# A change to a kernel

A Trainium2 kernel in raw Bass. Each change is traced through the code before it is run; then its result is given, and at the end why.

## The inputs

From the reference program:

~~~python
D_MODEL = 1024
BATCH = 1
SEQ = 256
DEPTH = 2
CHUNK = 64
Q_BLOCK = 128
NORM_EPS = 1e-6
NEG_INF = -1e30
N_EVEN = (DEPTH + 1) // 2
N_ODD = DEPTH // 2
RWKV_HEAD_DIM = 64
RWKV_WIDTH = D_MODEL // 2
RWKV_HEADS = RWKV_WIDTH // RWKV_HEAD_DIM
DECAY_LORA = 64
ICLR_LORA = 64
GATE_LORA = 160
RWKV_GN_EPS = 1e-5 * RWKV_HEAD_DIM
RWKV_SPLITS = (RWKV_WIDTH, 2 * RWKV_WIDTH, 3 * RWKV_WIDTH,
               3 * RWKV_WIDTH + DECAY_LORA, 3 * RWKV_WIDTH + DECAY_LORA + ICLR_LORA)
RWKV_COLS = 3 * RWKV_WIDTH + DECAY_LORA + ICLR_LORA + GATE_LORA
S5_WIDTH = D_MODEL - RWKV_WIDTH
S5_GROUP = 16
S5_GROUPS = S5_WIDTH // S5_GROUP
S5_STATE = 64
S5_DT_MIN = 1e-3
S5_DT_MAX = 1e-1
IN_COLS = RWKV_COLS + S5_WIDTH
MIX_WIDTH = RWKV_WIDTH + S5_WIDTH
DIFF_HEAD_DIM = 64
DIFF_V_DIM = 2 * DIFF_HEAD_DIM
DIFF_HEADS = D_MODEL // DIFF_V_DIM
DIFF_WIDTH = DIFF_HEADS * DIFF_V_DIM
MEM_LEN = 256
MEM_HEADS = 4
MEM_HEAD_DIM = D_MODEL // MEM_HEADS
D_FF = 2816
N_EXPERTS = 8
TOP_K = 2
def setup_inputs(seed=0):
    out = dict(first_inputs(seed))
    for name, value in second_inputs(seed + 1).items():
        if name != "x":
            out[name + "_2"] = value
    return out
def setup_inputs(seed=0):
    import zlib
    import numpy as np
    out = dict(_drawn_inputs(seed))
    spreads = {}
    factors = {'norm_xattn': 4.273,
     'norm_mem': 4.042,
     'xa_q_gain': 4.222,
     'xa_k_gain': 3.902,
     'rw_k_k': 8.0,
     's5_lam_re': 64.0,
     's5_b_glu': 2.932,
     'da_lam_q1': 4.105,
     'norm1_g_2': 5.443,
     'q_norm_g_2': 48.912,
     'k_norm_g_2': 44.296,
     'sg_norm_g_2': 64.0,
     'norm2_g_2': 21.605,
     'moe_b_router': 4.763,
     'sg_b_2': 8.0}
    for name, (base, spread) in spreads.items():
        noise = np.random.default_rng([zlib.crc32(name.encode()), seed]).standard_normal(out[name].shape)
        drawn = base * np.exp(spread * noise) if base else spread * noise
        out[name] = jnp.asarray(drawn.astype(out[name].dtype))
    for name, factor in factors.items():
        out[name] = (out[name] * factor).astype(out[name].dtype)
    return out
~~~

## The kernel

This version passes the check below. Parts that the changes do not touch are left out, as marked.

~~~python
import math
from contextlib import ExitStack
import numpy as np
import concourse.bass as bass
# ... lines 5 to 10 stand in the diff
D, S, M, P = 1024, 256, 256, 128
KT = D // P
CH = 256
# ... lines 14 to 18 left out
SP_ = 16
FF, FFE, NE = 2816, 3584, 8
RING, HALVES = 3, 4
# ... lines 22 to 92 left out
    at, out = 0, {}
# ... lines 94 to 98 left out
LAYER_AT, _ = offsets(LAYER_WIDTHS)
SMALL_W = LAYERS_AT + 2 * LAYER_W
def shape_constants():
# ... lines 102 to 106 left out
    row = (pos // 64).astype(f)[:, None] * inv
# ... lines 108 to 110 left out
    turn = np.zeros((P, P), f)
# ... lines 112 to 118 left out
    return {
# ... lines 120 to 125 left out
        "cos": np.cos(ang), "sin": np.sin(ang), "turn": turn,
        "dup": np.concatenate(dup, 1), "dupturn": np.concatenate([x @ turn for x in dup], 1),
# ... lines 128 to 137 stand in the diff
                  "fetch": 0, "half": 0}
        self.loops = []
        self.labels = []
    def enter(self, turn, per):
        self.loops.append((turn, per, dict(self.n)))
    def leave(self, turns):
        _, per, start = self.loops.pop()
        for k, n in self.n.items():
            assert n == start[k] + per.get(k, 0), (k, n - start[k], per)
            self.n[k] = start[k] + turns * per.get(k, 0)
    def value(self, k, offset=0, scale=1):
        v = (self.n[k] + offset) * scale
        for turn, per, _ in self.loops:
# ... lines 151 to 153 left out
    def add(self, k, by=1):
        self.n[k] += by
    def step(self, what):
        self.labels.append(what)
        self.add("meet")
        return self.value("meet", scale=3)
def build(nc, small, const, x_t, mem_t, w, out_t):
    ctx = ExitStack()
    with ctx:
        def sb(name, shape, dtype=F32):
            return ctx.enter_context(nc.sbuf_tensor(name, shape, dtype))
        def sem(name):
            return ctx.enter_context(nc.semaphore(name))
        ring = sb("ring", [P, RING, KT * 288])
        w_hi = sb("w_hi", [P, HALVES, 1024], F32R)
        w_lo = sb("w_lo", [P, HALVES, 1024], F32R)
        x_hi = sb("x_hi", [P, KT, S], F32R)
        x_lo = sb("x_lo", [P, KT, S], F32R)
        act_hi = sb("act_hi", [P, 2, 2, S], F32R)
        act_lo = sb("act_lo", [P, 2, 2, S], F32R)
        small_sb = sb("small_sb", [P, SMALL_W])
        const_sb = sb("const_sb", [P, CONST_W])
        layer_sb = sb("layer_sb", [P, LAYER_W])
        h = sb("h", [P, KT, S])
# ... lines 178 to 184 stand in the diff
            return small_sb[:, at + a:at + (width if b is None else b)]
        def lay(name, a=0, b=None):
            at, width = LAYER_AT[name]
            return layer_sb[:, at + a:at + (width if b is None else b)]
        def cst(name, a=0, b=None):
            at, width = CONST_AT[name]
            return const_sb[:, at + a:at + (width if b is None else b)]
        def slot(i, n=1):
            return arena[:, i:i + n, :].rearrange("p a b -> p (a b)")
        def tiles(ap, n=S):
            return ap.rearrange("p (t n) -> p t n", n=n)
        def flat(t):
            return t[:, :, :].rearrange("p a b -> p (a b)")
        def banks(b, n=1):
            return ps[:, b:b + n, :].rearrange("p a b -> p (a b)")
        def scalars(ap, shape):
            return ap.unsqueeze(2).to_broadcast(shape)
        def repeated(ap, shape):
            return ap.unsqueeze(1).to_broadcast(shape)
# ... lines 204 to 212 left out
        def silu_buf(f):
            return tiles(slot(5)[:, (f % 2) * 512:(f % 2) * 512 + 512])
        def gate_conv(f):
# ... lines 216 to 223 stand in the diff
        shift_tmp = tiles(slot(4, 3))
        R_, K_, V_, G_, A_, LW_, CL_, KK_ = (slot(i) for i in range(8))
# ... lines 226 to 250 left out
        loaded = sem("loaded")
        mem_loaded = sem("mem_loaded")
        arrived = [sem(f"arrived{i}") for i in range(RING)]
        hi_ready = sem("hi_ready")
        lo_ready = sem("lo_ready")
        half_used = sem("half_used")
        chunk_used = sem("chunk_used")
        evacuated = sem("evacuated")
        met = sem("met")
        passed = sem("passed")
        silu_done = sem("silu_done")
# ... lines 262 to 272 stand in the diff
            for turn, per, _ in at.loops:
                assert per.get(key, 0) % RING == 0
# ... lines 275 to 281 left out
        def stream(sp, at, src, width=CH, rows=KT):
            n = at.n["chunk"]
            s_, arr, _ = chunk_place(at)
            if n >= RING:
                sp.wait_ge(chunk_used, at.value("chunk", 1 - RING))
            dst = ring[:, s_, 0:rows * width].rearrange("p (k n) -> p k n", n=width)
            sp.dma_start(dst, src.rearrange("(k p) n -> p k n", p=P)).then_inc(arr, 16)
            at.add("chunk")
# ... lines 290 to 296 left out
        def stream_ff(sp, at, gate, up, down):
            for f in range(FF_STEPS):
                stream(sp, at, gate[:, f * CH:(f + 1) * CH])
                stream(sp, at, up[:, f * CH:(f + 1) * CH])
# ... lines 301 to 338 stand in the diff
            sp.dma_start(small_sb[:, :], small).then_inc(loaded, 16)
# ... lines 340 to 353 left out
            for l in range(2):
                stream_columns(sp, at, w["w_in_2"][l], 0, 2 * D)
                stream_columns(sp, at, w["w_out_2"][l], 0, D)
                up = w["ffn_w_up_2"][l]
# ... lines 358 to 361 left out
        mm = nc.tensor.matmul
        def next_chunk(pe, at, k_tiles=KT, width=CH):
# ... lines 364 to 366 left out
        def used(last, at):
            last.then_inc(chunk_used, 1)
            at.add("chunk")
        def next_half(pe, at, half, width=CH):
            pe.wait_ge(lo_ready, at.value("half", scale=2) + (half + 1))
            i = half_slot(at, half)
            return [w_[:, i, :].rearrange("p (k n) -> p k n", n=width) for w_ in (w_hi, w_lo)]
        def half_done(last, at, half):
            if half == 0:
                last.then_inc(half_used, 1)
# ... lines 377 to 379 left out
        def three(o, lhs, rhs, start=False, stop=False):
            mm(o, lhs[0], rhs[0], start=start, stop=False)
            mm(o, lhs[0], rhs[1], start=False, stop=False)
            return mm(o, lhs[1], rhs[0], start=False, stop=stop)
        def pe_project(pe, at, n, token=False):
            for c in range(n):
                if c >= 4:
                    pe.wait_ge(evacuated, at.value("evac", -3))
                for half in range(2):
                    ws = next_half(pe, at, half)
                    for i in range(2):
                        o = ps[:, c % 4, i * S:(i + 1) * S]
                        cs = slice(i * P, (i + 1) * P)
# ... lines 393 to 425 left out
        def pe_norm(pe, at, sq=mix, table="ones", groups=1, per=KT):
# ... lines 427 to 450 left out
        def ff_steps(eng, at, steps, per_pair, step, looped=True):
# ... lines 452 to 466 left out
        def pe_ff(pe, at, steps, looped=True):
# ... lines 468 to 481 left out
            def down(f):
                pe.wait_ge(act_ready, at.value("act", 1))
                for half in range(2):
                    ws = next_half(pe, at, half, D)
                    for o in range(KT):
                        cs = slice(o * P, (o + 1) * P)
                        last = three(banks(4, 4)[:, o * S:(o + 1) * S], (ws[0][:, 0, cs], ws[1][:, 0, cs]),
                                     (act_hi[:, f % 2, half, :], act_lo[:, f % 2, half, :]))
                    half_done(last, at, half)
                at.add("act")
            def step(f):
                gate_up(f)
                down(f - 1)
            gate_up(0)
            f = ff_steps(pe, at, steps, {"chunk": 6, "half": 6, "act": 2}, step, looped)
# ... lines 497 to 505 left out
        def pe_softmax(pe, at, units, unit=lambda u: u):
# ... lines 507 to 754 left out
        def pe_second_mixer(pe, at):
# ... lines 756 to 763 left out
            for g in range(2):
                cs = slice(g * S, (g + 1) * S)
# ... lines 766 to 772 left out
            pe.wait_ge(met, at.step("turned features, gating products"))
# ... lines 774 to 777 left out
            for qb in range(2):
# ... lines 779 to 792 left out
                pe.drain().then_inc(met, 1)
# ... lines 794 to 820 stand in the diff
            pe_project(pe, at, 6)
            pe_project_raw(pe, at, 288, 288)
# ... lines 823 to 828 left out
            pe_ff(pe, at, FF_STEPS)
            pe_norm(pe, at)
# ... lines 831 to 838 stand in the diff
                pe.wait_ge(met, at.step("the layer's small inputs"))
                pass_loop(pe, at)
# ... lines 841 to 848 left out
        def activate(o, i, func, **kw):
            return nc.scalar.activation(o, i, func, **kw)
        def copy(o, i, **kw):
            return nc.scalar.activation(o, i, ACT.Copy, **kw)
        def evac_one(eng, at, c, copy_out):
            eng.wait_ge(chunk_used, at.value("chunk", 1))
# ... lines 855 to 857 left out
        def evac_raw(act, at, copy_out):
# ... lines 859 to 861 left out
            act.wait_ge(met, at.step("projection copied out"))
            pass_loop(act, at)
        def leave_raw(dve, at):
# ... lines 865 to 867 left out
            dve.wait_ge(met, at.step("projection copied out"))
            pass_loop(dve, at)
        def split_hi(act, at, free=False):
# ... lines 871 to 879 left out
        def split_lo(dve, at):
            s_ = at.n["fetch"] % RING
            for half in range(2):
                i = half_slot(at, half)
                dve.wait_ge(hi_ready, at.value("half", scale=2) + (half + 1))
# ... lines 885 to 888 left out
        def act_project(act, at, n, copy_out=None, ahead=0):
# ... lines 890 to 900 left out
            act.wait_ge(met, at.step("projection copied out"))
            pass_loop(act, at)
        def dve_project(dve, at, n, copy_out=None, ahead=0):
# ... lines 904 to 914 left out
            dve.wait_ge(met, at.step("projection copied out"))
            pass_loop(dve, at)
        def act_root(act, o, i, scale, eps):
# ... lines 918 to 925 stand in the diff
            act.wait_ge(met, at.step("squares"))
            pass_loop(act, at)
            act.drain().then_inc(met, 1)
            act.wait_ge(met, at.step("sums of squares"))
            pass_loop(act, at)
            act_root(act, rstd[:, 0:groups * S], banks(4, 4)[:, 0:groups * S], 1.0 / dim, cst("eps"))
            if more:
                more()
            act.drain().then_inc(met, 1)
            act.wait_ge(met, at.step("roots"))
            pass_loop(act, at)
            act.drain().then_inc(met, 1)
            act.wait_ge(met, at.step("normed"))
            pass_loop(act, at)
        def act_softmax(act, at, scale, units):
# ... lines 941 to 944 left out
            act.wait_ge(met, at.step("scores less their maxima"))
# ... lines 946 to 959 left out
            act.wait_ge(met, at.step("transposes copied out"))
# ... lines 961 to 979 left out
        def act_ff(act, at, steps, convolved=False):
# ... lines 981 to 993 left out
            def step(f):
                split_hi(act, at)
                if not convolved:
                    silu(f - 1)
                split_hi(act, at)
                if convolved:
                    silu(f - 1)
                split_hi(act, at)
            f = ff_steps(act, at, steps, {"chunk": 6, "fetch": 6, "half": 6, "act": 2, "silu": 2}, step, not convolved)
# ... lines 1003 to 1152 left out
        def act_second_mixer(act, at):
# ... lines 1154 to 1164 left out
            act.wait_ge(met, at.step("turned features, gating products"))
# ... lines 1166 to 1169 left out
            for _ in range(2):
# ... lines 1171 to 1173 left out
                pass_loop(act, at)
                act.drain().then_inc(met, 1)
# ... lines 1176 to 1196 stand in the diff
            act_project(act, at, 6, lambda c, b: copy(z12[:, 2 * c:2 * c + 2, :], tiles(b)), 2)
            def lora_in(c, b):
# ... lines 1199 to 1208 left out
            act_ff(act, at, FF_STEPS)
# ... lines 1210 to 1218 stand in the diff
                act.wait_ge(met, at.step("the layer's small inputs"))
# ... lines 1220 to 1225 left out
        def tt(dve, o, a, b, op):
            nc.vector.tensor_tensor(o, a, b, op)
            dve.drain()
        def ts(dve, o, a, s1, s2=None, op0=ALU.mult, op1=None):
            nc.vector.tensor_scalar(o, a, s1, s2, op0, *([op1] if op1 is not None else []))
            dve.drain()
        def stt(dve, o, a, s, b, op0, op1):
            nc.vector.scalar_tensor_tensor(o, a, s, b, op0, op1)
            dve.drain()
        MUL, ADD, SUB = ALU.mult, ALU.add, ALU.subtract
        def split_x(dve):
# ... lines 1237 to 1243 stand in the diff
            nc.vector.tensor_tensor(sq[:, 0:n, :], src[:, 0:n, :], src[:, 0:n, :], MUL)
            if before:
                before()
# ... lines 1247 to 1258 stand in the diff
            pass_loop(dve, at)
            for t in range(n):
# ... lines 1261 to 1267 stand in the diff
                after()
# ... lines 1269 to 1271 left out
        def dve_residual(dve, at, n=4, ahead=0):
            dve_project(dve, at, n, ahead=ahead, copy_out=lambda c, b: nc.vector.tensor_tensor(h[:, 2 * c:2 * c + 2, :], tiles(b),
                                                                  h[:, 2 * c:2 * c + 2, :], ADD))
        def dve_softmax(dve, at, biased=None, lam=None):
# ... lines 1276 to 1286 left out
            dve.wait_ge(met, at.step("scores less their maxima"))
# ... lines 1288 to 1295 left out
            if lam is not None:
                second = total.rearrange("p (a c b) -> p a c b", c=2, b=2)[:, :, 1, :]
# ... lines 1298 to 1339 left out
        def dve_step(dve, at, f, gate=None, taps=None):
            split_lo(dve, at)
            if taps:
                dve_act(dve, at, f - 1, gate, taps, lambda: split_lo(dve, at))
            else:
                dve_act(dve, at, f - 1, gate)
                split_lo(dve, at)
            split_lo(dve, at)
        def dve_act(dve, at, f, gate=None, taps=None, between=None):
# ... lines 1349 to 1370 left out
        def dve_ff_end(dve, at, f, gate=None, taps=None):
            dve_act(dve, at, f, gate, taps)
            split_lo(dve, at)
            at.add("chunk")
            dve.drain().then_inc(met, 1)
            dve.wait_ge(met, at.step("down products"))
            pass_loop(dve, at)
            nc.vector.tensor_tensor(flat(h), banks(4, 4), flat(h), ADD)
            dve.drain().then_inc(met, 1)
            dve.wait_ge(met, at.step("residual"))
            pass_loop(dve, at)
# ... lines 1382 to 1641 left out
        def dve_second_mixer(dve, at):
# ... lines 1643 to 1651 left out
            dve_norm(dve, at, qk, qk, lambda t: lay("gq") if t < 4 else lay("gk"), 5, 1,
                     before=gating_squares, after=gating_normed)
            dve.drain().then_inc(met, 1)
            dve.wait_ge(met, at.step("turned features, gating products"))
# ... lines 1656 to 1674 left out
            for qb in range(2):
# ... lines 1676 to 1682 left out
                    split_x(dve)
                dve.drain().then_inc(met, 1)
# ... lines 1685 to 1731 stand in the diff
            dve_project(dve, at, 6, ahead=2)
# ... lines 1733 to 1739 left out
            f = ff_steps(dve, at, FF_STEPS, {"chunk": 6, "fetch": 6, "half": 6, "act": 2, "silu": 2},
                         lambda f: dve_step(dve, at, f))
            dve_ff_end(dve, at, f)
# ... lines 1743 to 1761 stand in the diff
                dve.drain().then_inc(met, 1)
                dve.wait_ge(met, at.step("the layer's small inputs"))
# ... lines 1764 to 1775 left out
        places = [Place(), Place(), Place()]
# ... lines 1777 to 1788 left out
        for other in places[1:]:
            for n, (a, b) in enumerate(zip(places[0].labels, other.labels)):
# ... lines 1791 to 1798 stand in the diff
    names = list(WIDTHS) + [f"{n}_{l}" for l in range(2) for n in LAYER_WIDTHS]
# ... lines 1800 to 1802 left out
    arrays = {
        "small": np.ascontiguousarray(np.concatenate([packed[n] for n in names], 1)),
        "const": np.concatenate([np.asarray(v, np.float32) for v in shape_constants().values()], 1),
# ... lines 1806 to 1811 stand in the diff
def kernel(**inputs):
# ... lines 1813 to 1821 left out
~~~

## The check

Each version is built for the chip and then run in the instruction-level simulator with its race detector on. The run must end, and the outputs must be finite and agree with the reference within bounds. A version can fail by a data race, a semaphore race, a deadlock, NaN or inf, wrong values, a read of memory that it has not written, or a refusal by the build. The simulator fills memory that was never written with NaN and refuses most reads of bytes that still belong to an earlier tile.

## Change 1, to the kernel above

~~~diff
--- before.py
+++ after.py
@@ -5,6 +5,7 @@
 from concourse import mybir
 F32 = mybir.dt.float32
 F32R = mybir.dt.float32r
+I32 = mybir.dt.int32
 ALU = mybir.AluOpType
 ACT = mybir.ActivationFunctionType
 AX = mybir.AxisListType.X
@@ -128,10 +129,38 @@
         "dist": np.abs(q - k).reshape(P, 2 * S),
         "hidden": np.where(k // 64 <= q // 64, 0.0, -BIG).reshape(P, 2 * S),
         "rev": np.broadcast_to(NE - np.arange(NE), (P, NE)),
+        "earlier": p[:, None] < p[None, :], "places": np.broadcast_to(np.arange(P), (P, P)),
+        "number": np.broadcast_to(np.arange(NE), (P, NE)),
         "eps": np.full((P, 1), 1e-6), "gn_eps": np.full((P, 1), 1e-5 * 64),
     }
 CONST_AT, CONST_W = offsets({n: v.shape[1] for n, v in shape_constants().items()})
-FF_STEPS, MOE_STEPS = FF // CH, NE * FFE // CH
+FF_STEPS = FF // CH
+EXTRA = 3
+SLOTS = NE + EXTRA
+WIDE = 512
+PER_SLOT = FFE // WIDE
+TURNS = SLOTS * PER_SLOT
+PIECES = 6 * TURNS
+RAWS, SPLITS = 4, 4
+def first_piece(g):
+    return 6 * g - 2 if g else 0
+def down_piece(g):
+    return 6 * g + 8 if g < TURNS - 1 else PIECES - 2
+def side_order():
+    out = [("turn", 0, 0), ("gather", 0, 0), ("gather", 0, 1)]
+    for s in range(SLOTS):
+        if s + 1 < SLOTS:
+            out += [("turn", s + 1, 0), ("gather", s + 1, 0), ("gather", s + 1, 1)]
+        if s:
+            out += [("scatter", s - 1, part) for part in range(4)]
+    return out + [("scatter", SLOTS - 1, part) for part in range(4)]
+SIDE_AT = {which: n + 1 for n, which in enumerate(side_order())}
+def expert_pieces(gate, up, down):
+    def columns(m):
+        return m.reshape(NE, 2, 4, P, PER_SLOT, WIDE).transpose(0, 4, 1, 3, 2, 5)
+    rows = down.reshape(NE, PER_SLOT, 2, 2, P, D).transpose(0, 1, 2, 4, 3, 5)
+    parts = [m.reshape(NE, PER_SLOT, 2, P, 2048) for m in (columns(gate), columns(up), rows)]
+    return np.concatenate(parts, 2).reshape(NE * 6 * PER_SLOT * P, 2048)
 class Place:
     def __init__(self):
         self.n = {"meet": 0, "chunk": 0, "evac": 0, "act": 0, "silu": 0, "conv": 0,
@@ -178,7 +207,21 @@
         mix = sb("mix", [P, KT, S])
         rstd = sb("rstd", [P, 2048])
         tiny = sb("tiny", [P, 272])
+        arena_at = nc.sbuf_base
         arena = sb("arena", [P, 18, 1024])
+        def over(name, at, shape, dtype=F32):
+            return nc.alloc_sbuf_tensor_at(name, shape, dtype, offset=arena_at + at)
+        more_hi = over("more_hi", 0, [P, 2, 2048], F32R)
+        more_lo = over("more_lo", 16384, [P, 2, 2048], F32R)
+        more_raw = over("more_raw", 32768, [P, 2048])
+        y_hi = over("y_hi", 40960, [P, D], F32R)
+        y_lo = over("y_lo", 45056, [P, D], F32R)
+        sel = over("sel", 49152, [P, 2, 2, P])
+        sel_t = over("sel_t", 51200, [P, 3, S], F32R)
+        prod = over("prod", 54272, [P, 2, WIDE])
+        silu = over("silu", 58368, [P, 2, WIDE])
+        route = over("route", 62464, [P, 256])
+        extra_expert = over("extra_expert", 63488, [P, 8], I32)
         ps = ctx.enter_context(nc.psum_tensor("ps", [P, 8, 512], F32))
         def sm(name, a=0, b=None):
             at, width = SMALL_AT[name]
@@ -216,8 +259,18 @@
             return tiles(slot(6)[:, (f % 2) * 512:(f % 2) * 512 + 512])
         def up_conv(f):
             return tiles(slot(7)[:, (f % 2) * 512:(f % 2) * 512 + 512])
-        gate_rep = slot(6, 2).rearrange("p (b e n) -> p b e n", b=2, n=P)
-        gate_bc = tiles(slot(8, 2))
+        x_tok = rstd[:, :].rearrange("p (b n) -> p b n", b=2)
+        rank_col = route[:, 0:2 * SLOTS].rearrange("p (b s) -> p b s", b=2)
+        gate_col = route[:, 32:32 + 2 * SLOTS].rearrange("p (b s) -> p b s", b=2)
+        gate_row = route[:, 64:67]
+        def raw_piece(n):
+            r = n % RAWS
+            return ring[:, r, 0:2048] if r < RING else more_raw[:, :]
+        def split_piece(n):
+            b = n % SPLITS
+            if b < 2:
+                return [t[:, 2 * b:2 * b + 2, :].rearrange("p a n -> p (a n)") for t in (w_hi, w_lo)]
+            return [t[:, b - 2, :] for t in (more_hi, more_lo)]
         def by64(ap):
             return ap.rearrange("p (j n) -> p j n", n=C)
         z12, zg = tiles(slot(0, 3)), tiles(slot(3)[:, 0:3 * S])
@@ -262,11 +315,28 @@
         conv_done = sem("conv_done")
         act_ready = sem("act_ready")
         result_ready = sem("result_ready")
+        arena_free = sem("arena_free")
+        slots_known = sem("slots_known")
+        piece_arrived = [sem(f"piece_arrived{i}") for i in range(RAWS)]
+        piece_hi = sem("piece_hi")
+        piece_lo = sem("piece_lo")
+        piece_used = sem("piece_used")
+        gate_silu = sem("gate_silu")
+        prod_done = sem("prod_done")
+        turned = sem("turned")
+        turned_hi = sem("turned_hi")
+        turned_lo = sem("turned_lo")
+        y_high = sem("y_high")
+        y_out = sem("y_out")
+        sel_built = sem("sel_built")
+        side_done = sem("side_done")
+        side_high = sem("side_high")
+        side_free = sem("side_free")
         stored = sem("stored")
         def pass_loop(eng, at):
             if at.loops:
                 eng.sem_inc(passed, 1)
-        SECOND = 14 + 16 + 3 * FF_STEPS + 16 + 16 + 3 * MOE_STEPS
+        SECOND = 14 + 16 + 3 * FF_STEPS + 16 + 16
         def chunk_place(at, key="chunk"):
             n = at.n[key]
             value = 16 * (n // RING + 1)
@@ -301,38 +371,34 @@
                 if f:
                     stream(sp, at, down[(f - 1) * CH:f * CH, :], D, 2)
             stream(sp, at, down[(FF_STEPS - 1) * CH:FF_STEPS * CH, :], D, 2)
-        EXPERT_PAIRS = FFE // CH // 2
-        def expert_loops(eng, at, per_pair, body, last=EXPERT_PAIRS):
-            parts = ((0, 1, 1, EXPERT_PAIRS), (1, NE - 1, 0, EXPERT_PAIRS), (NE - 1, NE, 0, last))
-            for e0, e1, j0, j1 in parts:
-                n = j1 - j0
-                with eng.Fori(e0, e1) as e:
-                    turn = e - e0 if e0 else e
-                    at.enter(turn, {k: n * v for k, v in per_pair.items()})
-                    with eng.Fori(j0, j1) as j:
-                        at.enter(j - j0 if j0 else j, per_pair)
-                        body(e, j)
-                        at.leave(n)
-                    at.leave(e1 - e0)
         def stream_moe(sp, at):
-            gate, up = w["moe_w_gate"][0], w["moe_w_up"][0]
-            down = w["moe_w_down"][0].rearrange("e f d -> (e f) d")
-            def gate_up(e, f):
-                for m in (gate, up):
-                    src = m[bass.ds(e, 1), :, bass.ds(f * CH, CH)]
-                    stream(sp, at, src.rearrange("e k n -> (e k) n"))
-            def down_rows(row):
-                stream(sp, at, down[bass.ds(row, CH), :], D, 2)
-            def pair(e, j):
-                gate_up(e, j * 2)
-                down_rows(e * FFE + j * (2 * CH) + -CH)
-                gate_up(e, j * 2 + 1)
-                down_rows(e * FFE + j * (2 * CH))
-            gate_up(0, 0)
-            gate_up(0, 1)
-            down_rows(0)
-            expert_loops(sp, at, {"chunk": 6}, pair)
-            down_rows(NE * FFE - CH)
+            moe = w["moe"].rearrange("(e c p) n -> e c p n", c=6 * PER_SLOT, p=P)
+            known = None
+            def piece(n, g, part):
+                e, f = divmod(g, PER_SLOT)
+                r = n % RAWS
+                if n >= RAWS:
+                    sp.wait_ge(piece_lo, n - RAWS + 1)
+                if n == RING:
+                    sp.wait_ge(arena_free, 1)
+                c = 6 * f + part
+                src = moe[e, c, :, :] if e < NE else moe[bass.ds(known[e - NE], 1), c, :, :].rearrange(
+                    "e p n -> (e p) n")
+                sp.dma_start(raw_piece(n), src).then_inc(piece_arrived[r], 16)
+            sp.wait_ge(chunk_used, at.n["chunk"])
+            for g in range(TURNS):
+                if g == NE * PER_SLOT:
+                    sp.wait_ge(slots_known, 1)
+                    known = [sp.value_load(extra_expert[0:1, i:i + 1], min_val=0, max_val=NE - 1)
+                             for i in range(EXTRA)]
+                for part in range(4):
+                    piece(first_piece(g) + part, g, part)
+                if g:
+                    for part in range(2):
+                        piece(down_piece(g - 1) + part, g - 1, 4 + part)
+            for part in range(2):
+                piece(down_piece(TURNS - 1) + part, TURNS - 1, 4 + part)
+            sp.wait_ge(piece_lo, PIECES)
         def sync_program(sp):
             at = Place()
             sp.dma_start(const_sb[:, :], const).then_inc(loaded, 16)
@@ -794,27 +860,127 @@
                 pe.wait_ge(met, at.step("attention output"))
                 pass_loop(pe, at)
             pe_project(pe, at, 4)
-        def pe_moe_gates(pe, at):
+        def pe_moe(pe, at):
+            pe.sem_inc(arena_free, 1)
             for b in range(2):
                 for k in range(KT):
                     mm(ps[:, 0, b * NE:(b + 1) * NE], mix[:, k, b * P:(b + 1) * P],
                        sm("w_router", k * NE, (k + 1) * NE), start=k == 0, stop=k == KT - 1)
-            pe.drain().then_inc(met, 1)
-            pe.wait_ge(met, at.step("logits"))
+            for b in range(2):
+                for k in range(KT):
+                    nc.tensor.transpose(banks(4 + 2 * b, 2)[:, k * P:(k + 1) * P], mix[:, k, b * P:(b + 1) * P],
+                                        cst("ident"))
+            pe.drain().then_inc(met, 1)
+            pe.wait_ge(met, at.step("logits, x token-major"))
             pe.drain().then_inc(met, 1)
             pe.wait_ge(met, at.step("the two largest logits"))
-            pe.drain().then_inc(met, 1)
-            pe.wait_ge(met, at.step("exponential of their difference"))
-            pe.drain().then_inc(met, 1)
-            pe.wait_ge(met, at.step("gates by token"))
-            for e in range(NE):
+            chosen = route[:, 96:112].rearrange("p (b e) -> p b e", b=2)
+            mm(ps[:, 0, 0:NE], cst("earlier"), chosen[:, 0, :], start=True, stop=True)
+            mm(ps[:, 0, NE:2 * NE], cst("earlier"), chosen[:, 1, :], start=True, stop=False)
+            mm(ps[:, 0, NE:2 * NE], cst("ones"), chosen[:, 0, :], start=False, stop=True)
+            mm(ps[:, 0, 2 * NE:3 * NE], cst("ones"), chosen[:, 0, :], start=True, stop=False)
+            mm(ps[:, 0, 2 * NE:3 * NE], cst("ones"), chosen[:, 1, :], start=False, stop=True)
+            pe.drain().then_inc(met, 1)
+            pe.wait_ge(met, at.step("exponential of their difference, ranks"))
+            def side_bank(*which):
+                n = SIDE_AT[which]
+                if n > 1:
+                    pe.wait_ge(side_free, n - 1)
+            def turn_selection(s):
+                side_bank("turn", s, 0)
+                pe.wait_ge(sel_built, s + 1)
                 for b in range(2):
-                    mm(banks(0, 4)[:, e * S + b * P:e * S + (b + 1) * P], gate_rep[:, b, e, :], cst("ident"),
-                       start=True, stop=True)
-            pe.drain().then_inc(met, 1)
-            pe.wait_ge(met, at.step("gates on every partition"))
-            pe.drain().then_inc(met, 1)
-            pe.wait_ge(met, at.step("gates copied out"))
+                    nc.tensor.transpose(ps[:, 7, b * P:(b + 1) * P], sel[:, s % 2, b, :], cst("ident"))
+                for b in range(2):
+                    last = mm(ps[:, 7, S:S + 1], sel[:, s % 2, b, :], gate_col[:, b, s:s + 1],
+                              start=b == 0, stop=b == 1)
+                last.then_inc(side_done, 1)
+            def gather(s, half):
+                side_bank("gather", s, half)
+                for k in range(4):
+                    for b in range(2):
+                        last = mm(ps[:, 7, k * P:(k + 1) * P],
+                                  x_tok[:, b, (4 * half + k) * P:(4 * half + k + 1) * P], sel[:, s % 2, b, :],
+                                  start=b == 0, stop=b == 1)
+                last.then_inc(side_done, 1)
+            def scatter(s, part):
+                side_bank("scatter", s, part)
+                pe.wait_ge(y_out, s + 1)
+                for t in range(2):
+                    cs = slice((2 * part + t) * P, (2 * part + t + 1) * P)
+                    o = ps[:, 7, t * S:(t + 1) * S]
+                    mm(o, y_hi[:, cs], sel_t[:, s % 3, :], start=True, stop=False)
+                    last = mm(o, y_lo[:, cs], sel_t[:, s % 3, :], start=False, stop=True)
+                last.then_inc(side_done, 1)
+            def columns(g, bank, n):
+                s = g // PER_SLOT
+                xs = slice((s % 2) * P, (s % 2) * P + P)
+                for part in range(2):
+                    pe.wait_ge(piece_lo, n + part + 1)
+                    hi, lo = (t.rearrange("p (k n) -> p k n", n=WIDE) for t in split_piece(n + part))
+                    for k in range(4):
+                        xk = 4 * part + k
+                        last = three(ps[:, bank, :], (x_hi[:, xk, xs], x_lo[:, xk, xs]), (hi[:, k, :], lo[:, k, :]),
+                                     xk == 0, xk == KT - 1)
+                    last.then_inc(piece_used, 1)
+            def gate(g):
+                if g > 1:
+                    pe.wait_ge(gate_silu, g - 1)
+                if g % PER_SLOT == 0:
+                    pe.wait_ge(side_free, SIDE_AT["gather", g // PER_SLOT, 1])
+                columns(g, g % 2, first_piece(g))
+            def up(g):
+                if g > 1:
+                    pe.wait_ge(prod_done, g - 1)
+                columns(g, 2 + g % 2, first_piece(g) + 2)
+            def turn(g):
+                pe.wait_ge(prod_done, g + 1)
+                if g:
+                    pe.wait_ge(turned_lo, g)
+                for q in range(4):
+                    last = nc.tensor.transpose(ps[:, 6, q * P:(q + 1) * P], prod[:, g % 2, q * P:(q + 1) * P],
+                                               cst("ident"))
+                last.then_inc(turned, 1)
+            def down(g):
+                s, f = divmod(g, PER_SLOT)
+                if f == 0 and s:
+                    pe.wait_ge(y_out, s)
+                pe.wait_ge(turned_lo, g + 1)
+                for part in range(2):
+                    n = down_piece(g) + part
+                    pe.wait_ge(piece_lo, n + 1)
+                    hi, lo = (t.rearrange("p (q n) -> p q n", n=D) for t in split_piece(n))
+                    for q in range(2):
+                        cs = slice(q * P, (q + 1) * P)
+                        for d in range(2):
+                            ds = slice(d * WIDE, (d + 1) * WIDE)
+                            last = three(ps[:, 4 + d, :], (act_hi[:, g % 2, part, cs], act_lo[:, g % 2, part, cs]),
+                                         (hi[:, q, ds], lo[:, q, ds]),
+                                         f == 0 and part == 0 and q == 0, f == PER_SLOT - 1 and part == 1 and q == 1)
+                    last.then_inc(piece_used, 1)
+            turn_selection(0)
+            for half in range(2):
+                gather(0, half)
+            for g in range(TURNS):
+                s, f = divmod(g, PER_SLOT)
+                gate(g)
+                if g:
+                    turn(g - 1)
+                up(g)
+                if g:
+                    down(g - 1)
+                if f == 0 and s + 1 < SLOTS:
+                    turn_selection(s + 1)
+                if f in (1, 2) and s + 1 < SLOTS:
+                    gather(s + 1, f - 1)
+                if f >= 3 and s:
+                    scatter(s - 1, f - 3)
+            turn(TURNS - 1)
+            down(TURNS - 1)
+            for part in range(4):
+                scatter(SLOTS - 1, part)
+            pe.drain().then_inc(met, 1)
+            pe.wait_ge(met, at.step("the experts' sum"))
         def tensor_program(pe, at):
             pe.wait_ge(loaded, 48)
             pe_norm(pe, at)
@@ -831,8 +997,7 @@
             pe_diff(pe, at)
             pe_memory(pe, at)
             pe_norm(pe, at)
-            pe_moe_gates(pe, at)
-            pe_ff(pe, at, MOE_STEPS)
+            pe_moe(pe, at)
             with pe.Fori(0, 2) as layer:
                 at.enter(layer, PER_LAYER)
                 pe.drain().then_inc(met, 1)
@@ -918,8 +1083,8 @@
             activate(o, i, ACT.Ln, scale=scale, bias=eps)
             act.drain()
             activate(o, o, ACT.Exp, scale=-0.5)
-        def act_norm(act, at, dim=D, groups=1, more=None, into_x=None):
-            if dim == D if into_x is None else into_x:
+        def act_norm(act, at, dim=D, groups=1, more=None, into_x=None, ahead=True):
+            if ahead and (dim == D if into_x is None else into_x):
                 split_hi(act, at, True)
                 split_hi(act, at, True)
             act.drain().then_inc(met, 1)
@@ -1176,21 +1341,66 @@
                 act.wait_ge(met, at.step("attention output"))
                 pass_loop(act, at)
             act_project(act, at, 4)
-        def act_moe_gates(act, at):
-            act.drain().then_inc(met, 1)
-            act.wait_ge(met, at.step("logits"))
+        def act_moe(act, at):
+            def high(n):
+                act.wait_ge(piece_arrived[n % RAWS], 16 * (n // RAWS + 1))
+                if n >= SPLITS:
+                    act.wait_ge(piece_used, n - SPLITS + 1)
+                copy(split_piece(n)[0], raw_piece(n)).then_inc(piece_hi, 1)
+            def side(which, s, part):
+                act.wait_ge(side_done, SIDE_AT[which, s, part])
+                if which == "turn":
+                    copy(sel_t[:, s % 3, :], ps[:, 7, 0:S])
+                    copy(gate_row[:, s % 3:s % 3 + 1], ps[:, 7, S:S + 1]).then_inc(side_free, 1)
+                if which == "gather":
+                    copy(x_hi[:, 4 * part:4 * part + 4, (s % 2) * P:(s % 2) * P + P],
+                         tiles(ps[:, 7, :], P)).then_inc(side_high, 1)
+            def gate_to_silu(g):
+                act.wait_ge(piece_used, first_piece(g) + 2)
+                if g > 1:
+                    act.wait_ge(prod_done, g - 1)
+                activate(silu[:, g % 2, :], ps[:, g % 2, :], ACT.Silu).then_inc(gate_silu, 1)
+            def turned_high(g):
+                act.wait_ge(turned, g + 1)
+                copy(act_hi[:, g % 2, :, :], tiles(ps[:, 6, :])).then_inc(turned_hi, 1)
+            def y_to_high(s):
+                act.wait_ge(piece_used, down_piece(PER_SLOT * s + PER_SLOT - 1) + 2)
+                if s:
+                    act.wait_ge(side_done, SIDE_AT["scatter", s - 1, 3])
+                copy(y_hi[:, :], banks(4, 2), scale=gate_row[:, s % 3:s % 3 + 1]).then_inc(y_high, 1)
+            high(0)
+            high(1)
+            act.drain().then_inc(met, 1)
+            act.wait_ge(met, at.step("logits, x token-major"))
+            copy(rstd[:, :], banks(4, 4))
             act.drain().then_inc(met, 1)
             act.wait_ge(met, at.step("the two largest logits"))
             activate(tiny[:, 100:102], tiny[:, 100:102], ACT.Exp)
             act.drain().then_inc(met, 1)
-            act.wait_ge(met, at.step("exponential of their difference"))
-            act.drain().then_inc(met, 1)
-            act.wait_ge(met, at.step("gates by token"))
-            act.drain().then_inc(met, 1)
-            act.wait_ge(met, at.step("gates on every partition"))
-            copy(slot(8, 2), banks(0, 4))
-            act.drain().then_inc(met, 1)
-            act.wait_ge(met, at.step("gates copied out"))
+            act.wait_ge(met, at.step("exponential of their difference, ranks"))
+            high(2)
+            side("turn", 0, 0)
+            side("gather", 0, 0)
+            side("gather", 0, 1)
+            for g in range(TURNS):
+                s, f = divmod(g, PER_SLOT)
+                if f == 1 and s + 1 < SLOTS:
+                    side("turn", s + 1, 0)
+                if f in (2, 3) and s + 1 < SLOTS:
+                    side("gather", s + 1, f - 2)
+                if f == 1 and s:
+                    y_to_high(s - 1)
+                n, end = first_piece(g) + 3, min(first_piece(g + 1) + 3, PIECES) if g + 1 < TURNS else PIECES
+                for i in range(n, end):
+                    high(i)
+                    if i == n + 1:
+                        if g:
+                            turned_high(g - 1)
+                        gate_to_silu(g)
+            turned_high(TURNS - 1)
+            y_to_high(SLOTS - 1)
+            act.drain().then_inc(met, 1)
+            act.wait_ge(met, at.step("the experts' sum"))
         def scalar_program(act, at):
             act.wait_ge(loaded, 48)
             act_norm(act, at)
@@ -1210,9 +1420,8 @@
             act_norm(act, at)
             act_diff(act, at)
             act_memory(act, at)
-            act_norm(act, at)
-            act_moe_gates(act, at)
-            act_ff(act, at, MOE_STEPS)
+            act_norm(act, at, ahead=False)
+            act_moe(act, at)
             with act.Fori(0, 2) as layer:
                 at.enter(layer, PER_LAYER_SILU)
                 act.drain().then_inc(met, 1)
@@ -1237,7 +1446,7 @@
             nc.vector.tensor_copy(x_hi[:, :, :], mix[:, :, :])
             dve.drain()
             nc.vector.tensor_tensor(x_lo[:, :, :], mix[:, :, :], x_hi[:, :, :], SUB)
-        def dve_norm(dve, at, src, dst, gain, groups=1, per=KT, sq=mix, before=None, after=None):
+        def dve_norm(dve, at, src, dst, gain, groups=1, per=KT, sq=mix, before=None, after=None, ahead=True):
             x = dst is None
             dst = mix if x else dst
             n = groups * per
@@ -1247,12 +1456,12 @@
             dve.drain().then_inc(met, 1)
             dve.wait_ge(met, at.step("squares"))
             pass_loop(dve, at)
-            if x:
+            if x and ahead:
                 split_lo(dve, at)
             dve.drain().then_inc(met, 1)
             dve.wait_ge(met, at.step("sums of squares"))
             pass_loop(dve, at)
-            if x:
+            if x and ahead:
                 split_lo(dve, at)
             dve.drain().then_inc(met, 1)
             dve.wait_ge(met, at.step("roots"))
@@ -1261,7 +1470,7 @@
                 g = t // per
                 nc.vector.scalar_tensor_tensor(dst[:, t, :], src[:, t, :], gain(t), rstd[:, g * S:(g + 1) * S],
                                                MUL, MUL)
-            if x:
+            if x and ahead:
                 dve.drain()
                 split_x(dve)
             if after:
@@ -1685,47 +1894,138 @@
                 dve.wait_ge(met, at.step("attention output"))
                 pass_loop(dve, at)
             dve_residual(dve, at)
-        def dve_moe_gates(dve, at):
+        def dve_moe(dve, at):
             shape = [P, 2, NE]
             def area(i):
                 return tiles(tiny[:, 128 + 16 * i:144 + 16 * i], NE)
-            logit, chosen, first, second = area(0), area(1), area(2), area(3)
+            def by_block(ap):
+                return ap.rearrange("p (b e) -> p b e", b=2)
+            logit, worth, first, second = area(0), area(1), area(2), area(3)
             top, mark = tiny[:, 96:98], tiny[:, 98:100]
             diff, p1, p2 = tiny[:, 100:102], tiny[:, 102:104], tiny[:, 104:106]
+            chosen, rank, place = (by_block(route[:, 96 + 16 * i:112 + 16 * i]) for i in range(3))
+            over_full, count = route[:, 144:152], route[:, 152:160]
+            taken = route[:, 160:160 + EXTRA * NE].rearrange("p (i e) -> p i e", i=EXTRA)
+            number = route[:, 184:184 + EXTRA]
+            picked = by_block(route[:, 192:208])
+            def low(n):
+                dve.wait_ge(piece_hi, n + 1)
+                hi, lo = split_piece(n)
+                nc.vector.tensor_tensor(lo, raw_piece(n), hi, SUB).then_inc(piece_lo, 1)
             def take_largest(o, largest):
                 nc.vector.reduce_max(largest, logit, AX)
                 dve.drain()
-                tt(dve, chosen, logit, scalars(largest, shape), ALU.is_ge)
-                tt(dve, chosen, chosen, repeated(cst("rev"), shape), MUL)
-                nc.vector.reduce_max(mark, chosen, AX)
+                tt(dve, worth, logit, scalars(largest, shape), ALU.is_ge)
+                tt(dve, worth, worth, repeated(cst("rev"), shape), MUL)
+                nc.vector.reduce_max(mark, worth, AX)
                 dve.drain()
-                tt(dve, o, chosen, scalars(mark, shape), ALU.is_ge)
-            dve.drain().then_inc(met, 1)
-            dve.wait_ge(met, at.step("logits"))
+                tt(dve, o, worth, scalars(mark, shape), ALU.is_ge)
+            def build_selection(s):
+                if s > 1:
+                    dve.wait_ge(side_done, SIDE_AT["gather", s - 2, 1])
+                nc.vector.tensor_scalar(sel[:, s % 2, 0, :], cst("places"), rank_col[:, 0, s:s + 1], None, ALU.is_equal)
+                nc.vector.tensor_scalar(sel[:, s % 2, 1, :], cst("places"), rank_col[:, 1, s:s + 1], None,
+                                        ALU.is_equal).then_inc(sel_built, 1)
+            def side(which, s, part):
+                if which == "gather":
+                    dve.wait_ge(side_high, 2 * s + part + 1)
+                    xs = slice((s % 2) * P, (s % 2) * P + P)
+                    nc.vector.tensor_tensor(x_lo[:, 4 * part:4 * part + 4, xs], tiles(ps[:, 7, :], P),
+                                            x_hi[:, 4 * part:4 * part + 4, xs], SUB).then_inc(side_free, 1)
+                if which == "scatter":
+                    dve.wait_ge(side_done, SIDE_AT[which, s, part])
+                    nc.vector.tensor_tensor(h[:, 2 * part:2 * part + 2, :], tiles(ps[:, 7, :]),
+                                            h[:, 2 * part:2 * part + 2, :], ADD).then_inc(side_free, 1)
+            def product(g):
+                dve.wait_ge(piece_used, first_piece(g) + 4)
+                dve.wait_ge(gate_silu, g + 1)
+                if g > 1:
+                    dve.wait_ge(turned, g - 1)
+                nc.vector.tensor_tensor(prod[:, g % 2, :], silu[:, g % 2, :], ps[:, 2 + g % 2, :],
+                                        MUL).then_inc(prod_done, 1)
+            def turned_low(g):
+                dve.wait_ge(turned_hi, g + 1)
+                nc.vector.tensor_tensor(act_lo[:, g % 2, :, :], tiles(ps[:, 6, :]), act_hi[:, g % 2, :, :],
+                                        SUB).then_inc(turned_lo, 1)
+            def y_to_low(s):
+                dve.wait_ge(y_high, s + 1)
+                nc.vector.scalar_tensor_tensor(y_lo[:, :], banks(4, 2), gate_row[:, s % 3:s % 3 + 1], y_hi[:, :],
+                                               MUL, SUB).then_inc(y_out, 1)
+            nc.vector.memset(route[:, :], 0.0)
+            low(0)
+            dve.drain().then_inc(met, 1)
+            dve.wait_ge(met, at.step("logits, x token-major"))
             tt(dve, logit, tiles(ps[:, 0, 0:2 * NE], NE), repeated(sm("b_router"), shape), ADD)
             take_largest(first, top)
             stt(dve, logit, first, -BIG, logit, MUL, ADD)
             take_largest(second, diff)
             tt(dve, diff, diff, top, SUB)
+            tt(dve, chosen, first, second, ADD)
             dve.drain().then_inc(met, 1)
             dve.wait_ge(met, at.step("the two largest logits"))
-            dve.drain().then_inc(met, 1)
-            dve.wait_ge(met, at.step("exponential of their difference"))
+            low(1)
+            dve.drain().then_inc(met, 1)
+            dve.wait_ge(met, at.step("exponential of their difference, ranks"))
+            ts(dve, rank, tiles(ps[:, 0, 0:2 * NE], NE), 1.0, None, ADD)
+            tt(dve, place, rank, chosen, MUL)
+            ts(dve, rank_col[:, :, 0:NE], place, -1.0, None, ADD)
+            build_selection(0)
+            build_selection(1)
             ts(dve, p1, diff, 1.0, None, ADD)
             nc.vector.reciprocal(p1, p1)
             dve.drain()
             tt(dve, p2, p1, diff, MUL)
             tt(dve, first, first, scalars(p1, shape), MUL)
             tt(dve, second, second, scalars(p2, shape), MUL)
-            tt(dve, first, first, second, ADD)
-            flat16 = tiny[:, 160:176]
-            nc.vector.tensor_copy(slot(6, 2).rearrange("p (b n) -> p b n", n=P), scalars(flat16, [P, 16, P]))
-            dve.drain().then_inc(met, 1)
-            dve.wait_ge(met, at.step("gates by token"))
-            dve.drain().then_inc(met, 1)
-            dve.wait_ge(met, at.step("gates on every partition"))
-            dve.drain().then_inc(met, 1)
-            dve.wait_ge(met, at.step("gates copied out"))
+            tt(dve, gate_col[:, :, 0:NE], first, second, ADD)
+            stt(dve, place, chosen, -float(P), place, MUL, ADD)
+            ts(dve, over_full, ps[:, 0, 2 * NE:3 * NE], float(P), None, ALU.is_gt)
+            nc.vector.tensor_tensor_scan(count, cst("ones", 0, NE), over_full, 0.0, MUL, ADD)
+            dve.drain()
+            for i in range(EXTRA):
+                ts(dve, taken[:, i, :], count, float(i + 1), None, ALU.is_equal)
+            tt(dve, taken, taken, repeated(over_full, [P, EXTRA, NE]), MUL)
+            for i in range(EXTRA):
+                mine = repeated(taken[:, i, :], shape)
+                tt(dve, picked, place, mine, MUL)
+                nc.vector.reduce_sum(rank_col[:, :, NE + i], picked, AX)
+                dve.drain()
+                tt(dve, picked, gate_col[:, :, 0:NE], mine, MUL)
+                nc.vector.reduce_sum(gate_col[:, :, NE + i], picked, AX)
+                dve.drain()
+            ts(dve, rank_col[:, :, NE:SLOTS], rank_col[:, :, NE:SLOTS], -1.0, None, ADD)
+            tt(dve, taken, taken, repeated(cst("number"), [P, EXTRA, NE]), MUL)
+            nc.vector.reduce_sum(number, taken, AX)
+            dve.drain()
+            nc.vector.tensor_copy(extra_expert[:, 0:EXTRA], number).then_inc(slots_known, 1)
+            side("gather", 0, 0)
+            side("gather", 0, 1)
+            for g in range(TURNS):
+                s, f = divmod(g, PER_SLOT)
+                if f in (2, 3) and s + 1 < SLOTS:
+                    side("gather", s + 1, f - 2)
+                if f >= 4 and s:
+                    side("scatter", s - 1, f - 4)
+                if f == 0 and s > 1:
+                    side("scatter", s - 2, 3)
+                if f == 1 and s:
+                    y_to_low(s - 1)
+                if f == 4 and s + 2 < SLOTS:
+                    build_selection(s + 2)
+                n, end = first_piece(g) + 2, min(first_piece(g + 1) + 2, PIECES) if g + 1 < TURNS else PIECES
+                for i in range(n, end):
+                    low(i)
+                    if i == n + 1 and g:
+                        turned_low(g - 1)
+                    if i == n + 3:
+                        product(g)
+            turned_low(TURNS - 1)
+            side("scatter", SLOTS - 2, 3)
+            y_to_low(SLOTS - 1)
+            for part in range(4):
+                side("scatter", SLOTS - 1, part)
+            dve.drain().then_inc(met, 1)
+            dve.wait_ge(met, at.step("the experts' sum"))
         def vector_program(dve, at):
             dve.wait_ge(loaded, 48)
             dve_norm(dve, at, h, None, lambda t: sm("g_mix", t, t + 1))
@@ -1743,19 +2043,8 @@
             dve_norm(dve, at, h, None, lambda t: sm("g_mix", KT + t, KT + t + 1))
             dve_diff(dve, at)
             dve_memory(dve, at, 1)
-            dve_norm(dve, at, h, None, lambda t: sm("g_ffn", KT + t, KT + t + 1))
-            dve_moe_gates(dve, at)
-            def gates(e):
-                return gate_bc[:, bass.ds(e, 1), :].to_broadcast([P, 2, S])
-            def expert_pair(e, j):
-                dve_step(dve, at, 3, gates(e))
-                dve_step(dve, at, 4, gates(e))
-            dve_step(dve, at, 1, gates(0))
-            dve_step(dve, at, 2, gates(0))
-            expert_loops(dve, at, {"chunk": 6, "fetch": 6, "half": 6, "act": 2, "silu": 2}, expert_pair,
-                         EXPERT_PAIRS - 1)
-            dve_step(dve, at, 5, gates(NE - 1))
-            dve_ff_end(dve, at, 5, gates(NE - 1))
+            dve_norm(dve, at, h, None, lambda t: sm("g_ffn", KT + t, KT + t + 1), ahead=False)
+            dve_moe(dve, at)
             with dve.Fori(0, 2) as layer:
                 at.enter(layer, PER_LAYER_SILU)
                 nc.vector.tensor_copy(layer_sb[:, :], small_sb[:, bass.ds(layer * LAYER_W + LAYERS_AT, LAYER_W)])
@@ -1791,8 +2080,7 @@
                 assert a == b, (n, a, b)
             assert len(places[0].labels) == len(other.labels)
 WEIGHTS = ["hy_w_in", "s5_w_glu", "hy_w_out", "xa_w_q", "xa_w_kv", "xa_w_o", "ff_w_gate", "ff_w_up",
-           "ff_w_down", "da_w_qkv", "da_w_o", "moe_w_gate", "moe_w_up", "moe_w_down", "w_in_2",
-           "w_out_2", "ffn_w_up_2", "ffn_w_down_2"]
+           "ff_w_down", "da_w_qkv", "da_w_o", "moe", "w_in_2", "w_out_2", "ffn_w_up_2", "ffn_w_down_2"]
 def launch_arrays(inputs):
     i = {k: np.asarray(v) for k, v in inputs.items()}
     packed = small_inputs(i)
@@ -1806,6 +2094,7 @@
         "x_t": np.ascontiguousarray(i["x"][0].T),
         "mem_t": np.ascontiguousarray(i["mem"][0].T),
     }
+    i["moe"] = expert_pieces(i["moe_w_gate"][0], i["moe_w_up"][0], i["moe_w_down"][0])
     for n in WEIGHTS:
         arrays[n] = np.ascontiguousarray(i[n])
     return arrays
~~~

### Trace

1. The hunks in diff order.
- Imports and constants: `I32`; const tables `earlier`, `places`, `number` (264 more columns); SLOTS 11, PER_SLOT 7, TURNS 77, PIECES 462; piece and side-bank numbering; `expert_pieces`.
- Buffers: eleven tensors laid over `arena` at byte offsets; views `x_tok` (over `rstd`), `rank_col`, `gate_col`, `gate_row`, `raw_piece`, `split_piece`.
- Semaphores: `arena_free`, `slots_known`, `piece_*`, `gate_silu`, `prod_done`, `turned*`, `y_*`, `sel_built`, `side_*`; `SECOND` drops the expert chunks.
- SP: `stream_moe` sends pieces. PE: `pe_moe`, banks 0-3 gate/up, 4-5 down, 6 turn, 7 side work.
- ACT: `ahead` flag and `act_moe`. DVE: `ahead` flag and `dve_moe`.
- Host: the `moe` array replaces three weights.

2. Arena bytes. `more_hi` is 0-16384, `more_lo` to 32768, `more_raw` to 40960, `y_hi` to 45056, `y_lo` to 49152, `sel` to 51200, `sel_t` to 54272, `prod` to 58368, `silu` to 62464, `route` to 63488, and `extra_expert` ends at 63520. The arena has 18*4096 = 73728. Nothing overlaps inside it. Const growth is 1056 bytes per partition; the full total depends on widths left out.

3. Is the first DMA into the arena ordered? Piece 3 writes `more_raw` after `sp.wait_ge(arena_free, 1)`. PE increments that after `pe_norm`, whose meetings pair with ACT's and DVE's up to "normed", each reached after a drain. Pieces 0-2 use the ring after `sp.wait_ge(chunk_used, at.n["chunk"])`. At the end `sp.wait_ge(piece_lo, PIECES)` protects the ring before ordinary streaming resumes. This closes.

4. Piece numbering. `first_piece` is 0, 4, 10, 16; `down_piece(0)` is 8, `down_piece(1)` is 14. SP sends for g=1 pieces 4-7, then 8 and 9 for down 0. PE consumes gate 4,5, up 6,7, down 8,9, the same order. At the end `first_piece(76)` = 454, `down_piece(75)` = 458 and `down_piece(76)` = 460, giving 462 pieces.

5. Do the first turns deadlock? ACT makes high 0, 1 and 2; DVE makes low 0 and 1. SP issues piece 4 after `piece_lo` 1. In turn 0 ACT makes 3 and 4; piece 4 needs `piece_used` 1, given by gate(0), which needs low 0 only for its first piece. ACT then waits for `piece_used` 2 in `gate_to_silu(0)`. DVE makes 2-5 and then `product(0)` waits for `piece_used` 4. PE's up(0) needs lows 2 and 3, already made. Low 5 needs high 5, which follows the silu. No cycle appears. A middle turn, g=10, has first piece 58 and down pieces 68, 69, with the same pattern.

6. Routing arithmetic. With `earlier` as k<i, the first matmul gives the exclusive rank in block 0; block 1 adds the block 0 total through `ones`. Each start=True finishes its own group before another start clears bank 0's bits; the Trainium skill's PSUM page says only the bits are cleared, not data. `place` is rank+1 for chosen tokens. After `stt(..., -float(P), ...)`, an overflow token holds rank+1-128. At most 512/129, so 3, experts can overflow, which matches EXTRA. Unused extra slots select nothing: rank -1, gate 0. The values close when their reads are ordered.

7. Who writes the operands of `turn_selection(0)`, and when? PE runs `side_bank("turn", 0, 0)`, where `SIDE_AT` is 1, so no wait is issued. It then runs `pe.wait_ge(sel_built, s + 1)`, meaning 1. Next come two transposes of `sel`, then `mm(ps[:, 7, S:S + 1], sel[:, s % 2, b, :], gate_col[:, b, s:s + 1], ...)`. The read is `gate_col[:, 0:2, 0]`, columns 32 and 43 of `route`.

8. DVE's order after the meeting is: `ts(dve, rank...)`, `tt(dve, place...)`, `ts(dve, rank_col...)`, `build_selection(0)`, `build_selection(1)`, then `p1`, reciprocal, `p2`, two scalings, and only then `tt(dve, gate_col[:, :, 0:NE], first, second, ADD)`. The increment `.then_inc(sel_built, 1)` in `build_selection(0)` fires on the second comparison, at least seven vector instructions before that write. The only previous contents of these bytes are zeros from `nc.vector.memset(route[:, :], 0.0)`.

9. Can another wait order the read? The last common meeting is "exponential of their difference, ranks", before DVE computes gates. `slots_known` is waited on by SP alone, at g=56. `side_free` is needed by gate(0) with value 3, but gate(0) follows `turn_selection(0)` and both gathers on PE. No wait lies between `sel_built` 1 and the matmul. The DVE write of `gate_col` and the PE read of it are therefore unordered. The transposes of `sel` itself are ordered; the gate operand is not covered. On a schedule where PE goes early, expert 0's gates are read as zero.

10. Does the fault extend to later slots? `turn_selection(1)` is side item 4 and waits for `side_free` 3. DVE gives 2 and 3 from `side("gather", 0, ...)`, after all `gate_col` and `rank_col` writes. So slot 1 onward is ordered; only slot 0 is exposed.

11. Bank 0: DVE reads the counts in `ts(dve, over_full, ps[:, 0, 2 * NE:3 * NE], ...)` after PE has started. PE's next bank 0 write is gate(0), held by `pe.wait_ge(side_free, SIDE_AT["gather", g // PER_SLOT, 1])` = 3, which DVE raises later. This closes. Bank 7 passes serially through `side_done`, `side_high` and `side_free`, each item waiting for n-1.

12. Remaining reuse. Banks 0-1 wait on `gate_silu`, banks 2-3 on `prod_done`, bank 6 on `turned_lo`, banks 4-5 on `y_out` at f==0. `sel` is rebuilt after the gather of slot s-2. `sel_t` and `gate_row` have three places: turn(s+1) replaces slot s-2, whose scatter finished in slot s-1. `y_hi` waits for the previous scatter's fourth part. These close.

13. Ranking. The fault that stands is DVE's late write of `gate_col[:, :, 0:NE]` against PE's read in `turn_selection(0)`. The missing order exists on every schedule, and the detector should report it ahead of any comparison of values. A build objection to an unseen detail remains a small possibility. The forecast is a data race on SBUF.

Verdict before the run: it fails with a data race (chance of passing: 5 in 100).

### Result

The version failed with a data race.

~~~text
RaceCondition: Single-core race (core 0)
WRITE(route_58) without proper synchronization with prior op READ(route_58) which is PE instruction #5953, but this WRITE is only synchronized with PE instructions through #5950.
Prior Instruction I-7205 :  PE Matmult out=[dt.float32@ps_set+3840:[[4096, 128], [1, 1]]] in=[dt.float32@route_58_set+32:[[256, 128], [1, 1]], dt.float32@sel_54_set:[[512, 128], [1, 128]]] start_tensor_calc=True stop_tensor_calc=False tile_size=(128, 128) tile_position=(0, 0) 
Current Instruction I-22421 : DVE TensorTensor out=[dt.float32@route_58_set+32:[[256, 128], [11, 2], [1, 8]]] in=[dt.float32@tiny_set+160:[[272, 128], [1, 16]], dt.float32@tiny_set+176:[[272, 128], [1, 16]]] op=AluOpType.add 
~~~

## Trying a fix

Steps 7 to 9 found this. PE #5953 reads route_58+32 and writes ps+3840, bank 7 column 256, for slot 0, block 0. DVE I-22421 is the late gate_col sum, reaching only PE #5950. A repair must raise sel_built after the last route write, covering the extra slots' columns too.

~~~diff
--- before.py
+++ after.py
@@ -1970,6 +1970,4 @@
             tt(dve, place, rank, chosen, MUL)
             ts(dve, rank_col[:, :, 0:NE], place, -1.0, None, ADD)
-            build_selection(0)
-            build_selection(1)
             ts(dve, p1, diff, 1.0, None, ADD)
             nc.vector.reciprocal(p1, p1)
@@ -1999,4 +1997,6 @@
             dve.drain()
             nc.vector.tensor_copy(extra_expert[:, 0:EXTRA], number).then_inc(slots_known, 1)
+            build_selection(0)
+            build_selection(1)
             side("gather", 0, 0)
             side("gather", 0, 1)
~~~

Both selections now follow every write of rank_col and gate_col, each drained, so sel_built 1 orders the PE read after the gates. Counts stay the same. DVE waits for nothing of PE between the ranks meeting and the new place, so no cycle arises. The early columns of rank_col are unchanged there. What remains is a fault that the first race hid, in the long piece pipeline or the register-addressed DMA. Chance of passing: 77 in 100.

The patched version passed the check.

The run confirms that the patched version orders slot 0's gate read, in the simulator; it was not run on a chip. The patch cures the fault but adds more order than needed, giving up the overlap of PE's first selection with DVE's work on the extra slots. "A repair must raise sel_built after the last route write" is false: of `route`, `turn_selection(0)` reads columns 32 and 43 alone, so by the printed code right after the `gate_col[:, :, 0:NE]` sum suffices, and ACT writes `gate_row` in `route` later still.

## Why change 1 failed

A semaphore increment does not order what its engine does after it: `sel_built` 1 stood for the selection, not for the gates computed afterwards. The rule comes from the Trainium skill's architecture page, by which engines run in parallel and synchronize only through semaphores. Before the change, DVE drained and raised `met` at "gates by token" before PE read any gate.

A chip is exposed too, as the code has no semaphore for this pair. Which side would win on silicon is not run.

The trace in hindsight. The forecast was right. Steps 7 to 9 decided it. The count in step 8 holds: two comparisons of `build_selection(1)`, then `p1`, reciprocal, `p2` and two scalings make seven. Step 11 overstates with "each item waiting for n-1": item 1, `("turn", 0, 0)`, issues no wait because of `if n > 1`, as step 7 itself says. Bank 7 is still safe then, since ACT's `copy(rstd[:, :], banks(4, 4))` is followed by a drain and a meeting. The pass of the patched version settles, for the simulator and the check's inputs, the doubts on build, piece deadlock, routing values and buffer reuse.

To carry over. When one semaphore hands another engine several operands, list every operand the consumer reads after the wait and check that each was written before the increment or is ordered by another wait, above all on the first trip, where the reuse wait that orders later trips is skipped.
